# A change to a kernel

A Trainium2 kernel in Tile. Each change is traced through the code before it is run; then its result is given, and at the end why.

## The inputs

From the reference program:

~~~python
D_MODEL = 1024
BATCH = 1
SEQ = 512
DEPTH = 2
DEC_BATCH = 8
DEC_SEQ = 16
PAST_LEN = 128
CHUNK = 64
N_MIXERS = 2
N_A = (DEPTH + 1) // 2
N_B = DEPTH // 2
EPS = 1e-5
EXPAND = 2
D_INNER = EXPAND * D_MODEL
SSM_HEAD_DIM = 64
SSM_HEADS = D_INNER // SSM_HEAD_DIM
SSM_STATE = 128
SSM_GROUPS = 8
HEADS_PER_GROUP = SSM_HEADS // SSM_GROUPS
GN = SSM_GROUPS * SSM_STATE
CONV_WIDTH = 4
CONV_DIM = D_INNER + 2 * GN
SSD_CHUNK = CHUNK
A_PROJ = D_INNER + CONV_DIM + SSM_HEADS
NORM_GROUP = D_INNER // SSM_GROUPS
G_WIDTH = EXPAND * D_MODEL
G_CHUNK = 128
G_GROUPS = 8
G_GROUP_DIM = G_WIDTH // G_GROUPS
B_PROJ = 3 * G_WIDTH
kernel_name = 'hybrid_ssd_gmlp_streaming_step'
_drawn_inputs = setup_inputs
def setup_inputs(seed: int = 0) -> dict:
    key = jax.random.key(seed)
    ks = jax.random.split(key, 20)
    f32 = jnp.float32
    def nrm(k, shape, scale):
        return scale * jax.random.normal(k, shape, f32)
    x_prompt = nrm(ks[0], (BATCH, SEQ, D_MODEL), 1.0)
    x_sample = nrm(ks[1], (DEC_BATCH, DEC_SEQ, D_MODEL), 1.0)
    cache_conv = nrm(ks[2], (N_A, DEC_BATCH, CONV_WIDTH - 1, CONV_DIM), 1.0)
    state_ssm = nrm(ks[3], (N_A, DEC_BATCH, SSM_HEADS, SSM_HEAD_DIM, SSM_STATE), 0.1)
    norm_w = 1.0 + nrm(ks[4], (DEPTH, D_MODEL), 0.1)
    final_norm_w = 1.0 + nrm(ks[5], (D_MODEL,), 0.1)
    a_w_in = nrm(ks[6], (N_A, D_MODEL, A_PROJ), D_MODEL ** -0.5)
    a_conv_w = nrm(ks[7], (N_A, CONV_WIDTH, CONV_DIM), CONV_WIDTH ** -0.5)
    a_conv_b = nrm(ks[8], (N_A, CONV_DIM), 0.02)
    dt0 = jnp.exp(jax.random.uniform(ks[9], (N_A, SSM_HEADS), f32, math.log(1e-3), math.log(1e-1)))
    a_dt_bias = dt0 + jnp.log(-jnp.expm1(-dt0))
    a_log = jnp.log(jax.random.uniform(ks[10], (N_A, SSM_HEADS), f32, 1.0, 16.0))
    a_d = 1.0 + nrm(ks[11], (N_A, SSM_HEADS), 0.1)
    a_norm_w = 1.0 + nrm(ks[12], (N_A, D_INNER), 0.1)
    a_w_out = nrm(ks[13], (N_A, D_INNER, D_MODEL), D_INNER ** -0.5)
    b_w_in = nrm(ks[14], (N_B, D_MODEL, B_PROJ), D_MODEL ** -0.5)
    b_ln_w = 1.0 + nrm(ks[15], (N_B, G_WIDTH), 0.1)
    b_ln_b = nrm(ks[16], (N_B, G_WIDTH), 0.02)
    b_w_sp = nrm(ks[17], (N_B, G_GROUPS, G_CHUNK, G_CHUNK), G_CHUNK ** -0.5)
    b_b_sp = 1.0 + nrm(ks[18], (N_B, G_GROUPS, G_CHUNK), 0.1)
    b_w_out = nrm(ks[19], (N_B, G_WIDTH, D_MODEL), G_WIDTH ** -0.5)
    return {'x_prompt': x_prompt, 'x_sample': x_sample,
            'cache_conv': cache_conv, 'state_ssm': state_ssm,
            'norm_w': norm_w, 'final_norm_w': final_norm_w,
            'a_w_in': a_w_in, 'a_conv_w': a_conv_w, 'a_conv_b': a_conv_b,
            'a_dt_bias': a_dt_bias, 'a_log': a_log, 'a_d': a_d,
            'a_norm_w': a_norm_w, 'a_w_out': a_w_out,
            'b_w_in': b_w_in, 'b_ln_w': b_ln_w, 'b_ln_b': b_ln_b,
            'b_w_sp': b_w_sp, 'b_b_sp': b_b_sp, 'b_w_out': b_w_out}
def setup_inputs(seed=0):
    import zlib
    import numpy as np
    out = dict(_drawn_inputs(seed))
    spreads = {}
    factors = {'b_ln_b': 2.911}
    for name, (base, spread) in spreads.items():
        noise = np.random.default_rng([zlib.crc32(name.encode()), seed]).standard_normal(out[name].shape)
        drawn = base * np.exp(spread * noise) if base else spread * noise
        out[name] = __import__('jax').numpy.asarray(drawn.astype(out[name].dtype))
    for name, factor in factors.items():
        out[name] = (out[name] * factor).astype(out[name].dtype)
    return out
~~~

## The kernel

This version passes the check below.

~~~python
from collections import deque
from contextlib import ExitStack
import concourse.bass as bass
import concourse.tile as tile
from concourse import mybir
from concourse._compat import with_exitstack
F32 = mybir.dt.float32
F32R = mybir.dt.float32r
I32 = mybir.dt.int32
AF = mybir.ActivationFunctionType
ALU = mybir.AluOpType
PSUM = bass.MemoryType.PSUM
P = 128
D = 1024
NT = 640
TT = 5
KD = D // P
HEADS = 32
GROUPS = 8
EPS = 1e-5
STEP = (-2 ** (-13 / 27), 2 ** (-4 / 9), -2 ** (-1 / 3))
SEED = 0x5EF9B8AF - 2 ** 31
HALVES = ((0, 384), (384, 640))
_C = {}
_off = 0
for _n, _w in (("nw0", 8), ("ident", 128), ("dtb", 32), ("alog", 32), ("sel", 32), ("blk", 8),
               ("triP", 128), ("triS", 128), ("sufP", 128), ("sufS", 128),
               ("convw", 128), ("convb", 32), ("dskip", 16), ("anw", 16), ("lnw", 16), ("lnb", 16)):
    _C[_n] = (_off, _off + _w)
    _off += _w
NCST = _off
NCST1 = _C["triP"][0]
@with_exitstack
def hybrid_step(ctx: ExitStack, tc: tile.TileContext, xin, xT0, cst, wdt, cache, wA, wAo, h0in, wB, wBv, wBo,
                lnwb, spc, bsp, nwb, y_out, nconv_out, sspP_out, sspS_out, v_out):
    nc = tc.nc
    V, S, G, T = nc.vector, nc.scalar, nc.gpsimd, nc.tensor
    const = ctx.enter_context(tc.tile_pool(name="const", bufs=1))
    wpool = ctx.enter_context(tc.tile_pool(name="wpool", bufs=3))
    npool = ctx.enter_context(tc.tile_pool(name="npool", bufs=1))
    small = ctx.enter_context(tc.tile_pool(name="small", bufs=4))
    ps_in = ctx.enter_context(tc.tile_pool(name="ps_in", bufs=2, space=PSUM))
    ps_m = ctx.enter_context(tc.tile_pool(name="ps_m", bufs=2, space=PSUM))
    ps_y = ctx.enter_context(tc.tile_pool(name="ps_y", bufs=2, space=PSUM))
    ps_op = ctx.enter_context(tc.tile_pool(name="ps_op", bufs=2, space=PSUM))
    h1 = const.tile([P, TT, D], F32, name="h1")
    csb = const.tile([P, NCST], F32, name="csb")
    ones = const.tile([P, P], F32, name="ones")
    V.memset(ones, 1.0)
    S.activation(small.tile([P, 1], F32, name="pre"), ones[:, 0:1], AF.Exp)
    def C(n):
        a, b = _C[n]
        return csb[:, a:b]
    ident, triP, triS = C("ident"), C("triP"), C("triS")
    def mm(out, lhsT, rhs, start=True, stop=True):
        T.matmul(out, lhsT=lhsT, rhs=rhs, start=start, stop=stop)
    def rsqrt(src, eps, n, src2=None):
        x = small.tile([P, n], F32, name="rx", tag="rx")
        r = small.tile([P, n], F32, name="rr", tag="rr")
        t = small.tile([P, n], F32, name="rt", tag="rt")
        if src2 is None:
            V.tensor_scalar(x, src, eps, None, ALU.add)
        else:
            V.scalar_tensor_tensor(x, src, eps, src2, ALU.add, ALU.add)
        V.tensor_scalar(r.bitcast(I32), x.bitcast(I32), 1, None, ALU.logical_shift_right)
        V.tensor_scalar(r.bitcast(I32), r.bitcast(I32), -1.0, float(0x5F3759DF if n > 1 else SEED), ALU.mult, ALU.add)
        for k in range(3):
            if n > 1:
                V.tensor_tensor(out=t, in0=r, in1=r, op=ALU.mult)
                V.scalar_tensor_tensor(t, t, -0.5, x, ALU.mult, ALU.mult)
                V.scalar_tensor_tensor(r, t, 1.5, r, ALU.add, ALU.mult)
            else:
                V.scalar_tensor_tensor(t, r, r, x, ALU.mult, ALU.mult)
                V.scalar_tensor_tensor(r, t, -3 * STEP[k] ** 2, r, ALU.add, ALU.mult)
        return r
    def wsplit(eng, pool, src, scale=None):
        raw = (pool or wpool).tile([P, 1024], F32, name="raw", tag="raw", bufs=2)
        nc.sync.dma_start(out=raw, in_=src)
        H = wpool.tile([P, 1024], F32R, name="wh", tag="wh", bufs=4)
        L = wpool.tile([P, 1024], F32R, name="wl", tag="wl", bufs=4)
        if scale is None:
            S.copy(out=H, in_=raw)
            eng.tensor_tensor(out=L, in0=raw, in1=H.bitcast(F32), op=ALU.subtract)
        else:
            S.activation(H, raw, AF.Identity, scale=scale)
            V.scalar_tensor_tensor(L, raw, scale, H.bitcast(F32), ALU.mult, ALU.subtract)
        return H, L
    class Stream:
        def __init__(self, srcs, ahead):
            self.srcs, self.ahead, self.got, self.n, self.pools = srcs, ahead, [], 0, {}
        def fill(self, ahead):
            while len(self.got) < min(len(self.srcs), self.n + ahead):
                i = len(self.got)
                self.got.append(wsplit(G if i in on_pool else V, self.pools.get(i), *self.srcs[i]))
        def first(self, n, between):
            raw = wpool.tile([P, 1024], F32, name="raw", tag="raw", bufs=2)
            H = wpool.tile([P, 1024], F32R, name="wh", tag="wh", bufs=4)
            L = wpool.tile([P, 1024], F32R, name="wl", tag="wl", bufs=4)
            for i in range(n):
                sl = slice(i * 1024 // n, (i + 1) * 1024 // n)
                nc.sync.dma_start(out=raw[:, sl], in_=self.srcs[0][0][:, sl])
                between(i)
                S.copy(out=H[:, sl], in_=raw[:, sl])
                V.tensor_tensor(out=L[:, sl], in0=raw[:, sl], in1=H[:, sl].bitcast(F32), op=ALU.subtract)
            self.got.append(None)
            self.n = 1
            return H, L
        def next(self, ahead=None):
            self.fill(1 + (self.ahead if ahead is None else ahead))
            r = self.got[self.n]
            self.got[self.n] = None
            self.n += 1
            return r
    def norm_tiles():
        xH = npool.tile([P, KD, NT], F32R, name="xH", tag="xH")
        xL = npool.tile([P, KD, NT], F32R, name="xL", tag="xL")
        return xH, xL
    def norm_first(zp, rb):
        xH, xL = norm_tiles()
        xt = zp.tile([P, KD, NT], F32, name="xt")
        nc.sync.dma_start(out=csb[:, :8], in_=cst[:, :8])
        nc.sync.dma_start(out=xt[:, 0, :], in_=xT0[0])
        dw = zp.tile([P, KD, HEADS], F32, name="dw")
        nc.sync.dma_start(out=dw, in_=wdt)
        dHL = zp.tile([P, KD, 2, HEADS], F32R, name="dHL")
        S.copy(out=dHL[:, :, 0], in_=dw)
        V.tensor_tensor(out=dHL[:, :, 1], in0=dw, in1=dHL[:, :, 0].bitcast(F32), op=ALU.subtract)
        W = stream.first(2, lambda i: [nc.sync.dma_start(out=xt[:, k, :], in_=xT0[k]) for k in ((1,), range(2, KD))[i]])
        nc.sync.dma_start(out=csb[:, 8:NCST1], in_=cst[:, 8:NCST1])
        acc = [zp.tile([P, NT], F32, name=f"sqa{i}") for i in range(2)]
        for k in range(KD):
            w = C("nw0")[:, k:k + 1]
            S.activation(xH[:, k, :], xt[:, k, :], AF.Identity, scale=w)
            V.scalar_tensor_tensor(xL[:, k, :], xt[:, k, :], w, xH[:, k, :].bitcast(F32), ALU.mult, ALU.subtract)
        stream.fill(1)
        warm = ps_op.tile([P, 512], F32, name="warm", tag="op")
        for _ in range(13):
            mm(warm[:, :P], ones, ones)
        pdt, px0 = [[pool.tile([P, 512], F32, name="pin", tag=tag)[:, :b - a] for a, b in HALVES]
                    for pool, tag in ((ps_y, "y"), (ps_in, "in"))]
        def dt_step(k):
            lw = dHL[:, k].rearrange("p a h -> p (a h)")
            for (a, b), o in zip(HALVES, pdt):
                mm(o[:64], lw, xH[:, k, a:b], start=(k == 0), stop=False)
                mm(o[:64], lw, xL[:, k, a:b], start=False, stop=(k == KD - 1))
        dt_step(0)
        for k in range(KD):
            if k + 1 < KD:
                dt_step(k + 1)
            for h in range(2):
                in_proj_step(W, (xH, xL), px0[h], h, k)
        dtT = zp.tile([64, NT], F32, name="dtT")
        for (a, b), o in zip(HALVES, pdt):
            S.copy(out=dtT[:, a:b], in_=o[:64])
        for k in range(KD):
            if k < 2:
                S.activation(acc[k], xt[:, k, :], AF.Square, scale=1.0 / 32)
            else:
                S.activation(xt[:, k, :], xt[:, k, :], AF.Square, scale=1.0 / 32)
                (V if k % 2 else G).tensor_tensor(out=acc[k % 2], in0=acc[k % 2], in1=xt[:, k, :], op=ALU.add)
        V.tensor_tensor(out=acc[0], in0=acc[0], in1=acc[1], op=ALU.add)
        rs = small.tile([P, TT], F32, name="rs0")
        def fin():
            pms = ps_m.tile([P, TT], F32, name="pms", tag="m")
            for t in range(TT):
                mm(pms[:, t:t + 1], acc[0][:, t * P:(t + 1) * P], ones[:, 0:1])
            V.tensor_copy(rs, rsqrt(pms, EPS, TT))
            ptd = ps_m.tile([P, TT, HEADS], F32, name="ptd", tag="m")
            for t in range(TT):
                mm(ptd[:, t, :], dtT[:, t * P:(t + 1) * P], C("sel")[:64])
            return ptd
        def half(a, b):
            pb = ps_m.tile([P, 512], F32, name="pb", tag="m")
            for t in range(a // P, b // P):
                dg = zp.tile([P, P], F32, name="dg", tag="dg", bufs=2)
                V.tensor_scalar(dg, ident, rs[:, t:t + 1], None, ALU.mult)
                mm(pb[:, t * P - a:(t + 1) * P - a], ones, dg)
            S.copy(out=rb[:, a:b], in_=pb[:, :b - a])
        return (xH, xL), px0, rs, fin, half
    def norm_tile(t, zp, nwt):
        ss = small.tile([P, 1], F32, name="ss")
        xs = zp.tile([P, D], F32, name=f"xs{t}")
        S.activation(xs, h1[:, t, :], AF.Square, scale=1.0 / 32, accum_out=ss)
        rs = rsqrt(ss, EPS, 1)
        V.scalar_tensor_tensor(xs, h1[:, t, :], rs, nwt, ALU.mult, ALU.mult)
        return xs
    def norm_transpose(xHL, t, xs):
        xH, xL = xHL
        tsl = slice(t * P, (t + 1) * P)
        for kk in range(2):
            pt = ps_y.tile([P, 4, P], F32, name="pt", tag="y")
            for k in range(4):
                T.transpose(out=pt[:, k, :], in_=xs[:, (4 * kk + k) * P:(4 * kk + k + 1) * P], identity=ident)
            hv = xH[:, 4 * kk:4 * kk + 4, tsl]
            S.copy(out=hv, in_=pt)
            V.tensor_tensor(out=xL[:, 4 * kk:4 * kk + 4, tsl], in0=pt, in1=hv.bitcast(F32), op=ALU.subtract)
    def in_proj_step(W, xT, o, h, k):
        (wH, wL), (xH, xL) = W, xT
        a, b = HALVES[h]
        ks = slice(k * P, (k + 1) * P)
        mm(o, wH[:, ks], xH[:, k, a:b], start=(k == 0), stop=False)
        mm(o, wH[:, ks], xL[:, k, a:b], start=False, stop=False)
        mm(o, wL[:, ks], xH[:, k, a:b], start=False, stop=(k == KD - 1))
    def token_sums(sq):
        ps = ps_m.tile([P, NT // 4], F32, name="pss", tag="m")
        sv = sq.rearrange("p (t j c) -> p j t c", j=4, c=32)
        for j in range(4):
            mm(ps[32 * j:32 * j + 32].rearrange("p (t c) -> p t c", c=32), ones[:, 0:32], sv[:, j])
        tr = small.tile([P, NT // 4], F32, name="tr", tag="tr", bufs=1)
        V.transpose(out=tr, in_=ps)
        return tr.rearrange("p (t c) -> p t c", c=32)[:, :, 0]
    side = deque()
    def pump(n=1):
        for _ in range(min(n, len(side))):
            side.popleft()()
    def in_proj(W, xT, pool=None, tag="in", at=(1, 3, 5, 7, 9, 11, 13)):
        outs = []
        for h, (a, b) in enumerate(HALVES):
            o = (pool or ps_in).tile([P, 512], F32, name="pin", tag=tag)[:, :b - a]
            outs.append(o)
            for k in range(KD):
                in_proj_step(W, xT, o, h, k)
                if 8 * h + k in at:
                    pump()
        return outs
    def out_proj(Ws, ys, acc, pieces=range(2 * TT), banks="oyoyoyoyoy", after=None, at=(1, 3)):
        for p in pieces:
            t, dh = p // 2, p % 2
            tsl = slice(t * P, (t + 1) * P)
            dsl = slice(dh * 512, (dh + 1) * 512)
            ps = bank(banks[p], "pop")
            n = len(ys)
            for i in range(n):
                (wH, wL), (yH, yL) = Ws[i], ys[i]
                mm(ps, yH[:, tsl], wH[:, dsl], start=(i == 0), stop=False)
                mm(ps, yL[:, tsl], wH[:, dsl], start=False, stop=False)
                mm(ps, yH[:, tsl], wL[:, dsl], start=False, stop=(i == n - 1))
            acc(ps, t, dsl)
            if after is not None:
                after(t, dsl, dh)
            if p in at:
                pump()
    def bank(b, n):
        return {"o": ps_op, "y": ps_y, "m": ps_m}[b].tile([P, 512], F32, name=n, tag={"o": "op"}.get(b, b))
    def split(dst_pool, src, tag, bufs=1):
        y = dst_pool.tile([P, 2, NT], F32R, name="yHL", tag=tag, bufs=bufs)
        S.copy(out=y[:, 0], in_=src)
        V.tensor_tensor(out=y[:, 1], in0=src, in1=y[:, 0].bitcast(F32), op=ALU.subtract)
        return y[:, 0], y[:, 1]
    def wo(g):
        return [(wAo[f], C("anw")[:, f:f + 1]) for f in (2 * g, 2 * g + 1)]
    units, names = [], []
    for g in range(GROUPS):
        part = [("x0", wA[16 + 2 * g]), ("x1", wA[17 + 2 * g])] if g != 1 else []
        part += [("B", wA[32 + g]), ("C", wA[40 + g]), ("z0", wA[2 * g])]
        if 0 < g < GROUPS - 1:
            part += [("o",) + w for w in wo(g - 1)]
        part.append(("z1", wA[2 * g + 1]))
        if g == 0:
            part += [("x0", wA[18]), ("x1", wA[19])]
        names += [p[0] for p in part]
        units += [p[1:] for p in part]
    units += wo(GROUPS - 2) + wo(GROUPS - 1)
    units += [(wBv[i],) for i in range(16)]
    for g in range(GROUPS):
        units += [(wB[f],) for f in (2 * g, 16 + 2 * g)]
        if 0 < g < GROUPS - 1:
            units += [(wBo[f],) for f in (2 * g - 2, 2 * g - 1)]
        units += [(wB[f],) for f in (2 * g + 1, 17 + 2 * g)]
    units += [(wBo[f],) for f in (12, 13, 14, 15)]
    on_pool = {3, 4, 5, 6} | {i for i, n in enumerate(names) if n in ("C","z0")}
    stream = Stream(units, 2)
    with ExitStack() as ca:
        ap = ca.enter_context(tc.tile_pool(name="ap", bufs=1))
        w1 = ca.enter_context(tc.tile_pool(name="w1", bufs=2))
        cp = ExitStack()
        pp = cp.enter_context(tc.tile_pool(name="pp", bufs=1))
        rb = ap.tile([P, NT], F32, name="rb")
        xT, px0, rs, norm_fin, norm_half = norm_first(pp, rb)
        ptds = []
        side.append(lambda: ptds.append(norm_fin()))
        side += [lambda h=h: norm_half(*h) for h in HALVES]
        px1 = in_proj(stream.next(), xT, ps_op, "op", at=(2, 10, 12))
        ptd = ptds[0]
        nc.sync.dma_start(out=csb[:, NCST1:], in_=cst[:, NCST1:])
        cw = ap.tile([P, 160], F32, name="cw")
        V.tensor_scalar(cw, csb[:, _C["convw"][0]:_C["convb"][1]], 0.5, None, ALU.mult)
        nea = ap.tile([P, HEADS], F32, name="nea")
        S.activation(nea, C("alog"), AF.Exp)
        xr = pp.tile([P, TT, HEADS], F32, name="xr")
        for t in range(TT):
            V.scalar_tensor_tensor(xr[:, t], ptd[:, t], rs[:, t:t + 1], C("dtb"), ALU.mult, ALU.add)
        u = pp.tile([P, TT, HEADS], F32, name="u")
        V.scalar_tensor_tensor(u, xr, -1.0, xr, ALU.mult, ALU.min)
        S.activation(u, u, AF.Exp)
        z = pp.tile([P, TT, HEADS], F32, name="z")
        V.tensor_scalar(z, u, 2.0, None, ALU.add)
        V.reciprocal(out=z, in_=z)
        V.tensor_tensor(out=z, in0=u, in1=z, op=ALU.mult)
        z2 = pp.tile([P, TT, HEADS], F32, name="z2")
        V.tensor_tensor(out=z2, in0=z, in1=z, op=ALU.mult)
        V.tensor_scalar(u, z2, 1.0 / 17, None, ALU.mult)
        for d in (15, 13, 11, 9, 7, 5, 3):
            V.scalar_tensor_tensor(u, u, 1.0 / d, z2, ALU.add, ALU.mult)
        V.tensor_scalar(z, z, 2.0, None, ALU.mult)
        V.scalar_tensor_tensor(u, u, 1.0, z, ALU.add, ALU.mult)
        dt = ap.tile([P, TT, HEADS], F32, name="dt")
        V.scalar_tensor_tensor(dt, xr, 0.0, u, ALU.max, ALU.add)
        dtA = pp.tile([P, TT, HEADS], F32, name="dtA")
        V.scalar_tensor_tensor(dtA, dt, -1.0, nea.rearrange("p (o h) -> p o h", o=1).broadcast_to([P, TT, HEADS]),
                               ALU.mult, ALU.mult)
        la = ap.tile([P, TT, HEADS], F32, name="la")
        esu = ap.tile([P, TT, HEADS], F32, name="esu")
        elt = ap.tile([P, HEADS], F32, name="elt")
        etot = ap.tile([P, 12, HEADS], F32, name="etot")
        V.tensor_copy(etot[:, 0:4, :], dtA[:, 0:4, :])
        V.tensor_tensor(out=etot[:, 4:12, :], in0=dtA[:, 4:5, :].broadcast_to([P, 8, HEADS]),
                        in1=C("blk").rearrange("p (b o) -> p b o", o=1).broadcast_to([P, 8, HEADS]), op=ALU.mult)
        dram = ca.enter_context(tc.tile_pool(name="dram", bufs=1, space=bass.MemoryType.DRAM))
        laT = pp.tile([HEADS, 2, NT], F32, name="laT")
        laD = dram.tile([HEADS, 2, NT], F32, name="laD")
        def cum_sums():
            pla = ps_m.tile([P, 2, TT, HEADS], F32, name="pla", tag="m")
            for t in range(TT):
                mm(pla[:, 0, t, :], triS if t == 4 else triP, dtA[:, t, :])
                mm(pla[:, 1, t, :], C("sufS") if t == 4 else C("sufP"), dtA[:, t, :])
            S.copy(out=la, in_=pla[:, 0])
            S.activation(esu, pla[:, 1], AF.Exp)
            S.activation(elt, la[:, 4, :], AF.Exp)
            ptot = ps_op.tile([P, 12, HEADS], F32, name="ptot", tag="op")
            mm(ptot, ones, etot)
            S.activation(etot, ptot, AF.Exp)
        def by_heads(a, b):
            plt = ps_y.tile([HEADS, 512], F32, name="plt", tag="y")
            for t in range(a // P, b // P):
                T.transpose(out=plt[:, t * P - a:(t + 1) * P - a], in_=la[:, t, :], identity=ident)
            S.copy(out=laT[:, 0, a:b], in_=plt[:, :b - a])
            if b == NT:
                S.activation(laT[:, 1], laT[:, 0], AF.Exp)
                nc.sync.dma_start(out=laD, in_=laT)
        def conv_io(g):
            cch = w1.tile([P, 4, 8, 3], F32, name="cch", tag="cch")
            nc.sync.dma_start(out=cch, in_=cache[g])
            return cch, w1.tile([P, 4, 9, 3], F32, name="nconv", tag="nconv")
        def conv_tile(o0, o1, ft, j, cch, nconv):
            xp = w1.tile([P, 667], F32, name="xp", tag="xp")
            xps = xp[:, 515:667].rearrange("p (b j) -> p b j", j=19)
            G.memset(xp[:, 0:3], 0.0)
            G.tensor_copy(out=xps[:, :, 0:3], in_=cch[:, j])
            V.tensor_tensor(out=xp[:, 3:387], in0=o0, in1=rb[:, 0:384], op=ALU.mult)
            V.tensor_tensor(out=xp[:, 387:515], in0=o1[:, 0:128], in1=rb[:, 384:512], op=ALU.mult)
            V.tensor_tensor(out=xps[:, :, 3:19], in0=o1[:, 128:256].rearrange("p (b j) -> p b j", j=16),
                            in1=rb[:, 512:640].rearrange("p (b j) -> p b j", j=16), op=ALU.mult)
            G.tensor_copy(out=nconv[:, j, 0, :], in_=xp[:, 512:515])
            G.tensor_copy(out=nconv[:, j, 1:9, :], in_=xps[:, :, 16:19])
            acc = w1.tile([P, 667], F32, name="acc", tag="acc")
            S.activation(acc[:, 0:664], xp[:, 0:664], AF.Identity, scale=cw[:, 4 * ft:4 * ft + 1],
                         bias=cw[:, 128 + ft:129 + ft])
            for k in range(1, 4):
                V.scalar_tensor_tensor(acc[:, 0:664], xp[:, k:k + 664], cw[:, 4 * ft + k:4 * ft + k + 1], acc[:, 0:664],
                                       ALU.mult, ALU.add)
            xc = w1.tile([P, NT], F32, name="xc", tag="xc", bufs=5)
            accs = acc[:, 515:667].rearrange("p (b j) -> p b j", j=19)[:, :, 0:16]
            xcs = xc[:, 512:].rearrange("p (b j) -> p b j", j=16)
            for o, a in ((xc[:, :512], acc[:, :512]), (xcs, accs)):
                S.activation(o, a, AF.Tanh)
                V.scalar_tensor_tensor(o, o, 1.0, a, ALU.add, ALU.mult)
            return xc
        cio = conv_io(0)
        pB = in_proj(stream.next(), xT, ps_y, "y")
        xcs = [conv_tile(*o, ft, j, *cio) for j, (o, ft) in enumerate(((px0, 0), (px1, 1), (pB, 16)))]
        side += [cum_sums] + [lambda h=h: by_heads(*h) for h in HALVES]
        pC = in_proj(stream.next(), xT, at=(2, 9, 11))
        pump(9)
        cz = ap.tile([P, 4, 2, 2, 16], F32, name="cz")
        V.memset(cz, 0.0)
        cp.close()
        wk = ca.enter_context(tc.tile_pool(name="wk", bufs=2))
        xcs.append(conv_tile(*pC, 24, 3, *cio))
        pend = {}
        for g in range(GROUPS):
            last = g == GROUPS - 1
            hsl = slice(4 * g, 4 * g + 4)
            if g > 1:
                cio = conv_io(g)
                xcs = [conv_tile(*in_proj(stream.next(), xT), 2 * g, 0, *cio)]
                side.append(pss_)
                xcs.append(conv_tile(*in_proj(stream.next(), xT, at=(9,)), 2 * g + 1, 1, *cio))
                pump(9)
            h0 = []
            for i in range(2):
                h_ = wk.tile([P, 4, 4, 64], F32, name="h0", tag="h0", bufs=2)
                nc.sync.dma_start(out=h_, in_=h0in[g, i])
                h0.append(h_)
            xdt = wk.tile([P, TT, 4, 64], F32, name="xdt", tag="xdt", bufs=1)
            xw = wk.tile([P, TT, 4, 64], F32, name="xw", tag="xw", bufs=1)
            Bt = wk.tile([P, TT, P], F32, name="Bt", tag="Bt", bufs=1)
            def to_tokens(j, ta, tb):
                n = tb - ta
                tp = ps_y.tile([P, n, P], F32, name="tp", tag="y")
                for t in range(ta, tb):
                    T.transpose(out=tp[:, t - ta, :], in_=xcs[j][:, t * P:(t + 1) * P], identity=ident)
                if j == 2:
                    S.copy(out=Bt[:, ta:tb, :], in_=tp)
                    if tb == TT:
                        stack_sample()
                else:
                    xv = tp.rearrange("p t (r q) -> p t r q", q=64)
                    h_ = slice(4 * g + 2 * j, 4 * g + 2 * j + 2)
                    r_ = slice(2 * j, 2 * j + 2)
                    dv = dt[:, ta:tb, h_].rearrange("p t (r o) -> p t r o", o=1).broadcast_to([P, n, 2, 64])
                    V.tensor_tensor(out=xdt[:, ta:tb, r_], in0=xv, in1=dv, op=ALU.mult)
                    ev = esu[:, ta:tb, h_].rearrange("p t (r o) -> p t r o", o=1).broadcast_to([P, n, 2, 64])
                    G.tensor_tensor(out=xw[:, ta:tb, r_], in0=xdt[:, ta:tb, r_], in1=ev, op=ALU.mult)
            stk = wk.tile([P, 4, 384], F32R, name="stk", tag="stk", bufs=1)
            stkf = stk.bitcast(F32)
            def stack_sample():
                hl = wk.tile([P, 2, 384], F32R, name="hl", tag="CBm", bufs=1)
                xv, Bv = xw[:, 4].rearrange("p r q -> p (r q)"), Bt[:, 4, :]
                S.copy(out=hl[:, 0, 256:], in_=Bv)
                V.tensor_tensor(out=hl[:, 1, 256:], in0=Bv, in1=hl[:, 0, 256:].bitcast(F32), op=ALU.subtract)
                S.copy(out=hl[:, 0, :256], in_=xv)
                V.tensor_tensor(out=hl[:, 1, :256], in0=xv, in1=hl[:, 0, :256].bitcast(F32), op=ALU.subtract)
                d = dram.tile([P, 2, 384], F32, name="dhl", tag="dhl", bufs=2)
                nc.sync.dma_start(out=d, in_=hl.bitcast(F32))
                dv = d.rearrange("(b s t) c f -> s c t b f", s=2, t=16)
                for s2 in range(2):
                    for c, (xc_, bc) in enumerate(((0, 0), (0, 1), (1, 0), (1, 1))):
                        ps = slice(64 * s2 + 16 * c, 64 * s2 + 16 * c + 16)
                        if xc_ == bc:
                            nc.sync.dma_start(out=stkf[ps], in_=dv[s2, bc])
                        else:
                            nc.sync.dma_start(out=stkf[ps, :, :256], in_=dv[s2, xc_, :, :, :256])
                            nc.sync.dma_start(out=stkf[ps, :, 256:], in_=dv[s2, bc, :, :, 256:])
            Es = {}
            def decay(r):
                h = 4 * g + r
                E_ = Es[r] = wk.tile([P, TT, P], F32, name="E", tag="E", bufs=4)
                nc.sync.dma_start(out=E_.rearrange("p t q -> p (t q)"), in_=laD[h:h + 1, 0, :].broadcast_to([P, NT]))
                for t in range(TT):
                    S.activation(E_[:, t, :], E_[:, t, :], AF.Relu, bias=la[:, t, h:h + 1], scale=-1.0)
                S.activation(E_, E_, AF.Exp, scale=-1.0)
            def queue(j, *rs):
                side.extend([lambda s_=s_: to_tokens(j, *s_) for s_ in ((0, 4), (4, 5))])
                for r in rs:
                    decay(r)
            if g:
                queue(0, *(() if g == 1 else (0,)))
                o = in_proj(stream.next(), xT, ps_m, "m", at=(3, 7, 11, 14))
                xcs.append(conv_tile(*o, 16 + g, 2, *cio))
                queue(1, *(() if g == 1 else (1,)))
                o = in_proj(stream.next(), xT, at=(3, 7, 11, 14))
                xcs.append(conv_tile(*o, 24 + g, 3, *cio))
                queue(2, *((0, 1, 2, 3) if g == 1 else (2, 3)))
            else:
                queue(0, 0)
                queue(1, 1)
                queue(2, 2, 3)
            x0, x1, Bf, Cf = xcs
            if g == 1:
                side.append(pss_)
            xs_ = (x0, x1)
            nc.sync.dma_start(out=nconv_out[g], in_=cio[1])
            def gate_in(at):
                zr = wk.tile([P, NT], F32, name="zr", tag="zr", bufs=2)
                for (a, b), o in zip(HALVES, in_proj(stream.next(), xT, at=at)):
                    V.tensor_tensor(out=zr[:, a:b], in0=o, in1=rb[:, a:b], op=ALU.mult)
                return zr
            zrs = [gate_in((1, 4, 7, 10, 12, 14) if g == 0 else (2, 6, 10, 14))]
            if g == 0:
                zrs.append(gate_in(()))
                for t in range(TT):
                    nc.sync.dma_start(out=h1[:, t, :], in_=xin[t])
            hs = wk.tile([P, 4, 4, 64], F32, name="hs", tag="hs", bufs=1)
            def prompt_states(t2):
                st = ps_op.tile([P, 2, 4, 64], F32, name="st", tag="op")
                for t in (2 * t2, 2 * t2 + 1):
                    mm(st[:, t % 2], Bt[:, t, :], xw[:, t])
                for t in (2 * t2, 2 * t2 + 1):
                    if t == 0:
                        S.copy(out=hs[:, 0], in_=st[:, 0])
                    else:
                        ev = etot[:, t, hsl].rearrange("p (r o) -> p r o", o=1).broadcast_to([P, 4, 64])
                        V.tensor_tensor(out=hs[:, t], in0=hs[:, t - 1], in1=ev, op=ALU.mult)
                        V.tensor_tensor(out=hs[:, t], in0=st[:, t % 2], in1=hs[:, t], op=ALU.add)
                if t2:
                    nc.sync.dma_start(out=sspP_out[g], in_=hs[:, 3])
            yss = wk.tile([P, 4, 64], F32, name="yss", tag="yss", bufs=1)
            def old_states():
                Cs = Cf[:, 512:640].rearrange("p (q e j) -> p q e j", q=4, e=2)
                for e in range(2):
                    V.tensor_copy(cz[:, :, e, e, :], Cs[:, :, e, :])
                yq = ps_op.tile([P, 4, 64], F32, name="yq", tag="op")
                for e in range(2):
                    for q in range(4):
                        mm(yq[32 * q:32 * q + 32], cz[:, q, e].rearrange("p a j -> p (a j)"),
                           h0[q // 2][:, (2 * q + e) % 4], start=(e == 0), stop=(e == 1))
                V.tensor_tensor(out=yss, in0=yq, in1=elt[:, hsl].rearrange("p (r o) -> p r o", o=1).broadcast_to([P, 4, 64]),
                                op=ALU.mult)
                for b in range(8):
                    hv = h0[b // 4][:, b % 4]
                    ev = etot[:, 4 + b, hsl].rearrange("p (r o) -> p r o", o=1).broadcast_to([P, 4, 64])
                    G.tensor_tensor(out=hv, in0=hv, in1=ev, op=ALU.mult)
            CBm = wk.tile([P, TT, P], F32, name="CBm", tag="CBm", bufs=1)
            def cb_prompt():
                cb = ps_m.tile([P, 4, P], F32, name="cb", tag="m")
                for t in range(4):
                    mm(cb[:, t, :], Bf[:, t * P:(t + 1) * P], Cf[:, t * P:(t + 1) * P])
                V.tensor_tensor(out=CBm[:, 0:4, :], in0=cb,
                                in1=triP.rearrange("p (o t) -> p o t", o=1).broadcast_to([P, 4, P]), op=ALU.mult)
            def cb_sample():
                cb = ps_m.tile([P, P], F32, name="cb4", tag="m")
                mm(cb, Bf[:, 512:640], Cf[:, 512:640])
                V.tensor_tensor(out=CBm[:, 4, :], in0=cb, in1=triS, op=ALU.mult)
            ssd = [lambda: prompt_states(0), old_states, cb_prompt, lambda: prompt_states(1), cb_sample]
            if 0 < g < GROUPS - 1:
                Wo = [stream.next(), stream.next()]
                some = lambda a, b: out_proj(Wo, *pend[g - 1], range(a, b), "yyomoooyoo")
                ssd[0]()
                some(0, 1)
                ssd[1]()
                ssd[2]()
                some(1, 2)
                ssd[3]()
                ssd[4]()
                some(2, 5)
            elif last:
                side.extend(ssd)
                zrs.append(gate_in((1, 3, 5, 7, 9, 11, 13)))
                pump(9)
            else:
                side.extend(ssd)
                xin1 = in_proj(stream.next(), xT, at=(1, 3, 5, 8, 10))
                pump(9)
                cio1 = conv_io(1)
            ys = []
            def mask(i):
                for e in range(2):
                    (G if i and (last or e) else V).tensor_tensor(out=Es[2 * i + e], in0=Es[2 * i + e], in1=CBm, op=ALU.mult)
            def pair(i):
                Ms = [Es[2 * i], Es[2 * i + 1]]
                yA = ps_y.tile([P, 512], F32, name="yA", tag="y")
                yB = ps_y.tile([P, 512], F32, name="yB", tag="y")
                ela = wk.tile([P, 384], F32, name="ela", tag="ela", bufs=1)
                for e in range(2):
                    h = 4 * g + 2 * i + e
                    nc.sync.dma_start(out=ela[64 * e:64 * e + 64], in_=laD[h:h + 1, 1, 128:512].broadcast_to([64, 384]))
                for t in range(1, 4):
                    mm(yB[:, t * P:(t + 1) * P], hs[:, t - 1, 2 * i:2 * i + 2, :], Cf[:, t * P:(t + 1) * P])
                mm(yB[:, 0:P], yss[:, 2 * i:2 * i + 2, :], ident, stop=False)
                for e in range(2):
                    mm(yB[64 * e:64 * e + 64, 0:P], xdt[:, 4, 2 * i + e, :], Ms[e][:, 4, :], start=False)
                for t in range(4):
                    for e in range(2):
                        mm(yA[64 * e:64 * e + 64, t * P:(t + 1) * P], xdt[:, t, 2 * i + e, :], Ms[e][:, t, :])
                V.tensor_tensor(out=ela, in0=yB[:, 128:512], in1=ela, op=ALU.mult)
                y = wk.tile([P, NT], F32, name="y", tag="y", bufs=2)
                dsk = C("dskip")[:, 2 * g + i:2 * g + i + 1]
                V.scalar_tensor_tensor(y[:, 512:640], xs_[i][:, 512:640], dsk, yB[:, 0:128], ALU.mult, ALU.add)
                V.scalar_tensor_tensor(y[:, 0:512], xs_[i][:, 0:512], dsk, yA, ALU.mult, ALU.add)
                V.tensor_tensor(out=y[:, 128:512], in0=y[:, 128:512], in1=ela, op=ALU.add)
                ys.append(y)
            def new_states(i, g=g, h0=h0, stk=stk):
                st = [ps_m.tile([P, 2, 4, 64], F32, name="st2", tag="m") for _ in range(2)]
                for q in range(2):
                    for e in range(2):
                        ps = slice(64 * e, 64 * e + 64)
                        mm(st[e][:, q], stk[ps, 2 * i + q, 256:], stk[ps, 2 * i + q, :256])
                hv = h0[i].rearrange("p (q e) r c -> p e q r c", e=2)
                for e in range(2):
                    V.tensor_tensor(out=hv[:, e], in0=st[e], in1=hv[:, e], op=ALU.add)
                nc.sync.dma_start(out=sspS_out[g, i], in_=h0[i])
            yHL = []
            def gate(i):
                y, zr = ys[i], zrs[i]
                th = wk.tile([P, NT], F32, name="th", tag="E", bufs=4)
                S.activation(th, zr, AF.Tanh, scale=0.5)
                V.scalar_tensor_tensor(th, th, 1.0, zr, ALU.add, ALU.mult)
                V.tensor_tensor(out=y, in0=y, in1=th, op=ALU.mult)
                yHL.append(split(npool, y, "xHxL"[2 * i:2 * i + 2]) if last else split(wk, y, f"yg{i}"))
                S.activation(y, y, AF.Square, scale=1.0 / 16)
            def pss_(g=g, ys=ys, yHL=yHL):
                rg = rsqrt(token_sums(ys[0]), 4 * EPS, TT)
                def acc(ps, t, dsl):
                    V.scalar_tensor_tensor(h1[:, t, dsl], ps, rg[:, t:t + 1], h1[:, t, dsl], ALU.mult, ALU.add)
                pend[g] = (yHL, acc)
            states = [lambda q=q, f=new_states: f(q) for q in range(2)]
            mask(0)
            pair(0)
            mask(1)
            if g == 0:
                nxcs = [conv_tile(*xin1, 2, 0, *cio1)]
                side.extend(states)
                nxcs.append(conv_tile(*in_proj(stream.next(), xT, at=(1, 15)), 3, 1, *cio1))
                pair(1)
                gate(0)
                gate(1)
            elif not last:
                some(5, 10)
                pair(1)
                gate(0)
                side.extend(states)
                zrs.append(gate_in((3, 10)))
                pump(9)
                gate(1)
            else:
                gate(0)
                Wo = [stream.next(), stream.next()]
                side.extend(states)
                out_proj(Wo, *pend[g - 1], range(0, 4), "ooyo", at=(0, 3))
                pair(1)
                gate(1)
                out_proj(Wo, *pend.pop(g - 1), range(4, 10))
            V.tensor_tensor(out=ys[0], in0=ys[0], in1=ys[1], op=ALU.add)
            if g == 0:
                xcs, cio = nxcs, cio1
        pss_()
    out_proj([stream.next(), stream.next()], *pend.pop(GROUPS - 1))
    with ExitStack() as cb_:
        bp = cb_.enter_context(tc.tile_pool(name="bp", bufs=1))
        hT = hH, hL = norm_tiles()
        rsb = bp.tile([P, 8, 2, P], F32, name="rsb")
        def row_sums(q, g4):
            pr = ps_m.tile([P, 4, P], F32, name="pr", tag="m")
            mm(pr, ones, spt[:, q, 4 * g4:4 * g4 + 4, :])
            S.copy(out=rsb[:, 4 * g4:4 * g4 + 4, q, :], in_=pr)
        v = bp.tile([P, TT, 4, 512], F32, name="v", tag="v")
        st6 = bp.tile([P, TT, 4, 6], F32, name="st6")
        def v_tile(Wv, vb, t, mid=lambda: None):
            tsl = slice(t * P, (t + 1) * P)
            ps = bank("oomm"[(vb * TT + t) % 4], "pv")
            for k in range(KD):
                wH, wL = Wv[k // 2]
                ws = slice((k % 2) * 512, (k % 2) * 512 + 512)
                mm(ps, hH[:, k, tsl], wH[:, ws], start=(k == 0), stop=False)
                mm(ps, hL[:, k, tsl], wH[:, ws], start=False, stop=False)
                mm(ps, hH[:, k, tsl], wL[:, ws], start=False, stop=(k == KD - 1))
                if k == 3:
                    mid()
                if t == 4 and k % 2:
                    stream.fill(k // 2 + 1)
            S.activation(v[:, t, vb, :], ps, AF.Gelu)
            V.bn_stats(out=st6[:, t, vb, :], in_=v[:, t, vb, :])
            if vb == 3:
                mv = small.tile([P, 2], F32, name="mv")
                V.bn_aggr(out=mv, in_=st6[:, t])
                rs = rsqrt(mv[:, 1:2], EPS, 1)
                for q in range(4):
                    V.tensor_scalar(v[:, t, q, :], v[:, t, q, :], mv[:, 0:1], rs, ALU.subtract, ALU.mult)
        cv = ExitStack()
        rpool = cv.enter_context(tc.tile_pool(name="rpool", bufs=2))
        stream.pools.update({stream.n + i: rpool for i in range(16) if i % 4 > 1})
        with tc.tile_pool(name="xsp", bufs=1) as xsp:
            nw1 = xsp.tile([P, D], F32, name="nw1")
            nc.sync.dma_start(out=nw1, in_=nwb[0])
            Wv = [stream.next(0) for _ in range(4)]
            spt = bp.tile([P, 2, 8, P], F32, name="spt")
            nc.sync.dma_start(out=spt, in_=spc)
            bsb = bp.tile([P, 8, 2, P], F32, name="bsb")
            nc.sync.dma_start(out=bsb, in_=bsp)
            G.memset(spt[64:128, 0, :, 0:64], 0.0)
            fnw_sb = bp.tile([P, D], F32, name="fnw_sb")
            nc.sync.dma_start(out=fnw_sb, in_=nwb[1])
            xss = [norm_tile(t, xsp, nw1) for t in range(2)]
            norm_transpose(hT, 0, xss[0])
            row_sums(0, 0)
            row_sums(0, 1)
            def next_norm(t):
                norm_transpose(hT, t, xss[t])
                if t + 1 < TT:
                    xss.append(norm_tile(t + 1, xsp, nw1))
            for t in range(TT):
                v_tile(Wv, 0, t, (lambda: next_norm(t + 1)) if t + 1 < TT else lambda: None)
        for vb in range(1, 4):
            Wv = [stream.next(0) for _ in range(4)]
            for t in range(TT):
                v_tile(Wv, vb, t)
                if vb == 2 and t < 2:
                    row_sums(1, t)
        cv.close()
        wk = cb_.enter_context(tc.tile_pool(name="wkb", bufs=2))
        def accB(ps, t, dsl):
            V.scalar_tensor_tensor(h1[:, t, dsl], ps, 0.5, h1[:, t, dsl], ALU.mult, ALU.add)
        prev = []
        for g in range(GROUPS):
            yHL = []
            for i in range(2):
                f = 2 * g + i
                if i and 0 < g < GROUPS - 1:
                    out_proj([stream.next(), stream.next()], prev, accB, banks="oommoommoo")
                uu = wk.tile([P, NT], F32, name="uu", tag="uu", bufs=2)
                for (a, b), o in zip(HALVES, in_proj(stream.next(), hT)):
                    S.activation(uu[:, a:b], o, AF.Gelu)
                th = wk.tile([P, NT], F32, name="thb", tag="thb", bufs=1)
                for (a, b), o in zip(HALVES, in_proj(stream.next(), hT)):
                    S.activation(th[:, a:b], o, AF.Tanh, scale=0.5)
                    V.scalar_tensor_tensor(th[:, a:b], th[:, a:b], 1.0, o, ALU.add, ALU.mult)
                V.tensor_tensor(out=uu, in0=uu, in1=th, op=ALU.mult)
                sp = ps_y.tile([P, 4, P], F32, name="sp", tag="y")
                sq = ps_y.tile([P, P], F32, name="sq", tag="y")
                vc = slice((f % 4) * P, (f % 4) * P + P)
                for t in range(4):
                    mm(sp[:, t, :], v[:, t, f // 4, vc], spt[:, 0, g, :])
                mm(sq, v[:, 4, f // 4, vc], spt[:, 1, g, :])
                lw, lb = C("lnw")[:, f:f + 1], C("lnb")[:, f:f + 1]
                qb = wk.tile([P, 2, P], F32, name="qb", tag="qb", bufs=1)
                V.scalar_tensor_tensor(qb, rsb[:, g], lb, bsb[:, g], ALU.mult, ALU.add)
                sb = wk.tile([P, TT, P], F32, name="sb", tag="sb", bufs=1)
                V.scalar_tensor_tensor(sb[:, 0:4], sp, lw, qb[:, 0:1, :].broadcast_to([P, 4, P]), ALU.mult, ALU.add)
                V.scalar_tensor_tensor(sb[:, 4], sq, lw, qb[:, 1, :], ALU.mult, ALU.add)
                if g < 4:
                    vb, vs = f // 2, slice((f % 2) * 256, (f % 2) * 256 + 256)
                    lwb = wk.tile([P, 2, 256], F32, name="lwb", tag="lwb", bufs=1)
                    nc.sync.dma_start(out=lwb, in_=lnwb[vb, :, :, vs])
                    G.tensor_tensor(out=lwb[:, 0], in0=v[:, 4, vb, vs], in1=lwb[:, 0], op=ALU.mult)
                    G.tensor_tensor(out=lwb[:, 0], in0=lwb[:, 0], in1=lwb[:, 1], op=ALU.add)
                    nc.sync.dma_start(out=v_out[:, vb, vs], in_=lwb[:, 0])
                y = uu
                V.tensor_tensor(out=y, in0=uu, in1=sb.rearrange("p a b -> p (a b)"), op=ALU.mult)
                yHL.append(split(wk, y, "yh", 4))
            prev2, prev = prev, yHL
        oo = bp.tile([P, TT, D], F32, name="oo", tag="v")
        ssf = bp.tile([P, TT, 2], F32, name="ssf")
        def final(t, dsl, dh):
            o = oo[:, t]
            S.activation(o[:, dsl], h1[:, t, dsl], AF.Square, scale=1.0 / 32, accum_out=ssf[:, t, dh:dh + 1])
            G.tensor_tensor(out=h1[:, t, dsl], in0=h1[:, t, dsl], in1=fnw_sb[:, dsl], op=ALU.mult)
            if dh == 0:
                return
            r = rsqrt(ssf[:, t, 0:1], EPS, 1, ssf[:, t, 1:2])
            for d in (slice(0, 512), slice(512, 1024)):
                if t >= TT - 2 and d.start:
                    V.tensor_scalar(h1[:, t, d], h1[:, t, d], r, None, ALU.mult)
                else:
                    S.activation(h1[:, t, d], h1[:, t, d], AF.Identity, scale=r)
                nc.sync.dma_start(out=y_out[t, :, d], in_=h1[:, t, d])
        banks = "oommoommoo"
        out_proj([stream.next(), stream.next()], prev2, accB, banks=banks)
        out_proj([stream.next(), stream.next()], prev, accB, banks=banks, after=final)
def _layout(i):
    import numpy as np
    f32 = np.float32
    ac = np.ascontiguousarray
    x = np.concatenate([i["x_prompt"].reshape(512, D), i["x_sample"].reshape(128, D)], 0).reshape(TT, P, D)
    c = np.zeros((P, NCST), f32)
    def put(n, a):
        c[:a.shape[0], _C[n][0]:_C[n][1]] = a
    p = np.arange(P)
    same = (p[:, None] // 16) == (p[None, :] // 16)
    put("ident", np.eye(P, dtype=f32))
    put("triP", (p[:, None] <= p[None, :]).astype(f32))
    put("triS", ((p[:, None] <= p[None, :]) & same).astype(f32))
    put("sufP", (p[:, None] > p[None, :]).astype(f32))
    put("sufS", ((p[:, None] > p[None, :]) & same).astype(f32))
    put("blk", ((p[:, None] // 16) == np.arange(8)[None, :]).astype(f32))
    put("sel", (np.arange(64)[:, None] % 32 == np.arange(32)[None, :]).astype(f32))
    put("nw0", i["norm_w"][0].reshape(KD, P).T)
    put("alog", np.broadcast_to(i["a_log"][0][None, :], (P, HEADS)))
    put("dtb", np.broadcast_to(i["a_dt_bias"][0][None, :], (P, HEADS)))
    put("convw", i["a_conv_w"][0].reshape(4, 32, P).transpose(2, 1, 0).reshape(P, 128))
    put("convb", i["a_conv_b"][0].reshape(32, P).T)
    put("dskip", np.repeat(i["a_d"][0], 64).reshape(16, P).T)
    put("anw", i["a_norm_w"][0].reshape(16, P).T)
    put("lnw", i["b_ln_w"][0].reshape(16, P).T)
    put("lnb", i["b_ln_b"][0].reshape(16, P).T)
    order = np.array([[2 * g, 2 * g + 1, 16 + g, 24 + g] for g in range(GROUPS)])
    cache = i["cache_conv"][0].reshape(8, 3, 32, P).transpose(2, 3, 0, 1)[order].transpose(0, 2, 1, 3, 4)
    def ftiles(w):
        n = w.shape[1] // P
        return w.reshape(KD, P, n, P).transpose(2, 1, 0, 3).reshape(n, P, 1024)
    wA = i["a_w_in"][0]
    h0 = i["state_ssm"][0].reshape(2, 4, GROUPS, 4, 64, P).transpose(2, 0, 5, 1, 3, 4)
    wB = i["b_w_in"][0]
    wBuz = np.concatenate([wB[:, :2048], wB[:, 4096:]], 1)
    wBv = wB[:, 2048:4096].reshape(4, 2, P, 4, 512).transpose(3, 0, 2, 1, 4).reshape(16, P, 1024)
    lnwb = np.stack([i["b_ln_w"][0].reshape(4, 512), i["b_ln_b"][0].reshape(4, 512)], 1)
    lnwb = np.broadcast_to(lnwb[:, None], (4, P, 2, 512))
    wsp = i["b_w_sp"][0]
    spc = np.zeros((P, 2, 8, P), f32)
    spc[:, 0] = wsp.transpose(2, 0, 1)
    ws = wsp[:, :16, :16].transpose(2, 0, 1)
    for b in range(8):
        spc[16 * b:16 * b + 16, 1, :, 16 * b:16 * b + 16] = ws
    bsp = np.stack([i["b_b_sp"][0], np.tile(i["b_b_sp"][0][:, :16], (1, 8))], 1)
    bsp = np.broadcast_to(bsp[None], (P, 8, 2, P))
    nwb = np.broadcast_to(np.stack([i["norm_w"][1], i["final_norm_w"]])[:, None, :], (2, P, D))
    return {k: ac(a) for k, a in dict(
        xin=x, xT0=x.reshape(NT, D).T.reshape(KD, P, NT), cst=c, wdt=wA[:, 6144:].reshape(KD, P, HEADS).transpose(1, 0, 2), cache=cache, wA=ftiles(wA[:, :6144]), wAo=i["a_w_out"][0].reshape(16, P, D), h0in=h0,
        wB=ftiles(wBuz), wBv=wBv, wBo=i["b_w_out"][0].reshape(16, P, D), lnwb=lnwb, spc=spc, bsp=bsp, nwb=nwb).items()}
_OUTS = [("y", (TT, P, D)), ("nconv", (GROUPS, P, 4, 9, 3)), ("sspP", (GROUPS, P, 4, 64)),
         ("sspS", (GROUPS, 2, P, 4, 4, 64)), ("vs", (P, 4, 512))]
def kernel(**inputs):
    import numpy as np
    import concourse.bacc as _bacc
    import concourse.tile as _tile
    from concourse import mybir as _mybir
    from concourse.bass_utils import run_bass_kernel_spmd as _run
    arrays = _layout({k: np.asarray(a) for k, a in inputs.items()})
    nc = _bacc.Bacc("TRN2", target_bir_lowering=False, num_devices=1)
    args = [nc.dram_tensor(n, a.shape, _mybir.dt.from_np(a.dtype), kind="ExternalInput").ap() for n, a in arrays.items()]
    for n, shape in _OUTS:
        args.append(nc.dram_tensor("out_" + n, shape, F32, kind="ExternalOutput").ap())
    with _tile.TileContext(nc) as tc, tc.manual_schedule(engines={_mybir.EngineType.PE}):
        hybrid_step(tc, *args)
    r = _run(nc, [arrays], core_ids=[0]).results[0]
    y, nconv, sspP, sspS, vs = (np.asarray(r["out_" + n]) for n, _ in _OUTS)
    y = y.reshape(NT, D)
    order = np.array([[2 * g, 2 * g + 1, 16 + g, 24 + g] for g in range(GROUPS)])
    raw = np.empty((9, 3, 32, P), np.float32)
    raw[:, :, order] = nconv.transpose(3, 4, 0, 2, 1)
    nconv = raw.reshape(9, 3, 4096)
    sspP = sspP.transpose(0, 2, 3, 1).reshape(1, 1, HEADS, 64, P)
    sspS = sspS.transpose(1, 3, 0, 4, 5, 2).reshape(1, 8, HEADS, 64, P)
    ac = np.ascontiguousarray
    return (ac(y[:512].reshape(1, 512, D)), ac(y[512:].reshape(8, 16, D)), ac(nconv[0:1][None]), ac(sspP),
            ac(nconv[1:][None]), ac(sspS), ac(vs.reshape(1, 8, 16, 2048)))
~~~

## The check

Each version is built for the chip and then run in the instruction-level simulator with its race detector on. The run must end, and the outputs must be finite and agree with the reference within bounds. A version can fail by a data race, a semaphore race, a deadlock, NaN or inf, wrong values, a read of memory that it has not written, or a refusal by the build. The simulator fills memory that was never written with NaN and refuses most reads of bytes that still belong to an earlier tile. Tile gives a tile its slot at its first write; tiles of one tag take their slots in the order in which the code first writes them, while other ready work may be reordered; a deadlock over slots is found when the kernel is built.

## Change 1, to the kernel above

~~~diff
--- before.py
+++ after.py
@@ -242,13 +242,17 @@
                 pump()
     def bank(b, n):
         return {"o": ps_op, "y": ps_y, "m": ps_m}[b].tile([P, 512], F32, name=n, tag={"o": "op"}.get(b, b))
-    def split(dst_pool, src, tag, bufs=1):
-        y = dst_pool.tile([P, 2, NT], F32R, name="yHL", tag=tag, bufs=bufs)
-        S.copy(out=y[:, 0], in_=src)
-        V.tensor_tensor(out=y[:, 1], in0=src, in1=y[:, 0].bitcast(F32), op=ALU.subtract)
+    def split(dst_pool, src, tag, scale=None):
+        y = dst_pool.tile([P, 2, NT], F32R, name="yHL", tag=tag, bufs=1)
+        if scale is None:
+            S.copy(out=y[:, 0], in_=src)
+            V.tensor_tensor(out=y[:, 1], in0=src, in1=y[:, 0].bitcast(F32), op=ALU.subtract)
+        else:
+            S.activation(y[:, 0], src, AF.Identity, scale=scale)
+            V.scalar_tensor_tensor(y[:, 1], src, scale, y[:, 0].bitcast(F32), ALU.mult, ALU.subtract)
         return y[:, 0], y[:, 1]
     def wo(g):
-        return [(wAo[f], C("anw")[:, f:f + 1]) for f in (2 * g, 2 * g + 1)]
+        return [(wAo[f],) for f in (2 * g, 2 * g + 1)]
     units, names = [], []
     for g in range(GROUPS):
         part = [("x0", wA[16 + 2 * g]), ("x1", wA[17 + 2 * g])] if g != 1 else []
@@ -577,7 +581,8 @@
                 S.activation(th, zr, AF.Tanh, scale=0.5)
                 V.scalar_tensor_tensor(th, th, 1.0, zr, ALU.add, ALU.mult)
                 V.tensor_tensor(out=y, in0=y, in1=th, op=ALU.mult)
-                yHL.append(split(npool, y, "xHxL"[2 * i:2 * i + 2]) if last else split(wk, y, f"yg{i}"))
+                w = C("anw")[:, 2 * g + i:2 * g + i + 1]
+                yHL.append(split(npool, y, "xHxL"[2 * i:2 * i + 2], w) if last else split(wk, y, f"yg{i}", w))
                 S.activation(y, y, AF.Square, scale=1.0 / 16)
             def pss_(g=g, ys=ys, yHL=yHL):
                 rg = rsqrt(token_sums(ys[0]), 4 * EPS, TT)
@@ -729,7 +734,7 @@
                 return
             r = rsqrt(ssf[:, t, 0:1], EPS, 1, ssf[:, t, 1:2])
             for d in (slice(0, 512), slice(512, 1024)):
-                if t >= TT - 2 and d.start:
+                if t == TT - 1 and d.start:
                     V.tensor_scalar(h1[:, t, d], h1[:, t, d], r, None, ALU.mult)
                 else:
                     S.activation(h1[:, t, d], h1[:, t, d], AF.Identity, scale=r)
~~~

### Trace

1. The hunks, in order.
   - `split` loses its `bufs` parameter. Its fourth parameter is now `scale=None`, and the tile is always taken with `bufs=1`. A new branch writes y[:, 0] by `S.activation(..., AF.Identity, scale=scale)` and y[:, 1] by `V.scalar_tensor_tensor`.
   - `wo(g)` gives one-element tuples, so `wAo` tiles are no longer multiplied by `anw` in `wsplit`.
   - `gate` takes `w = C("anw")[:, 2g+i]`, shape [128, 1], and passes it as the fourth argument on both branches.
   - `final` gives V the second half only for t = 4, where it was t = 3 and 4.

2. Hunk 2, unit lists. `part += [("o",) + w for w in wo(g - 1)]` yields ("o", wAo[f]), and `units += [p[1:] ...]` yields (wAo[f],). `wsplit(..., *self.srcs[i])` then has scale None, so it runs `S.copy` and `eng.tensor_tensor`. Is the engine legal for these units? `on_pool` holds 3 to 6 and the indices named "C" or "z0". Group 0 has x0, x1, B, C, z0, z1, x0, x1 at 0 to 7, so no "o" unit sits in 3 to 6. The "o" units use V. All operands are SBUF. The number and order of units are unchanged. This closes.

3. Hunk 3, algebra. The weight is per inner feature. Partition p of y for group g, pair i, is feature (2g+i)*128+p, and `put("anw", ...reshape(16, P).T)` places exactly that value in column 2g+i. Row p of `wAo[2g+i]` used the same value before. Moving the factor from the stationary or moving weight to y leaves the product over p the same. Does the norm see the weight? `S.activation(y, y, AF.Square, scale=1.0 / 16)` follows the split and reads y, which the split only reads. So `token_sums(ys[0])` still sums unweighted squares, as before. `rg` multiplies per token at the end. The values agree.

4. Hunk 3, bytes and writers. `anw` lies past `NCST1`, and is written by the DMA `csb[:, NCST1:]` before the first gate. The low part is `src*scale - H`, with H the rounded product, so H + L gives the weighted value to the same order as before. The operands `src`, `scale` and H are SBUF and start at partition 0. The [128, 1] fp32 scalar is legal on both engines. In phase A the tags are "yg0", "yg1" or "xH", "xL", each with bufs 1 before and after. With four arguments now meaning (pool, src, tag, scale), these calls are consistent.

5. Hunk 1, the remaining caller. Phase B has `yHL.append(split(wk, y, "yh", 4))`, and no hunk touches it. The fourth positional argument was `bufs`; it is now `scale`. So 4 arrives as `scale`, and "yh" is allocated with `bufs=1`. Two consequences follow: y is multiplied by 4, and the four slots become one.

6. First consequence alone: `scale is None` is false, so H is round(4y) and L is 4y - H. `accB` adds 0.5 times the product to `h1`. The branch would be four times too strong in `y_out`, which is a finite wrong value, provided the kernel gets built and runs.

7. Second consequence: how many "yh" tiles must be alive? In phase B, g = 0, i = 0 writes tile A0. At g = 0, i = 1 the next split writes tile A1. Both go into `yHL`, which becomes `prev`. The first reader of either outside `split` is `out_proj([...], prev, accB, banks="oommoommoo")` at g = 1, i = 1. By then g = 1, i = 0 has also called split for B0. The passing version needed A0, A1, B0 and B1 and had four slots.

8. With one slot, A0 takes it at its first write. A1's first write, `S.activation(y[:, 0], src, ...)`, must wait for A0's release, which depends on all of A0's accessors. A0's readers outside `split` are the matmuls of that `out_proj`. For piece p = 0: i = 0 issues three matmuls on A0, then i = 1 issues three on A1, and piece 1 returns to A0. The last read of A0 is in piece 9. TensorE is in `manual_schedule`, so its order is as written: piece 9's reads of A0 stand behind piece 0's reads of A1.

9. Could the order be broken by other ready work moving up? The reads of A1 in piece 0 need A1's data, A1's data needs the slot, the slot needs A0's last read in piece 9, and that read follows piece 0's reads of A1 on TensorE, whose matmuls start and complete in program order, as the Trainium skill's TensorE page says. The cycle holds whatever S, V or G do. Does a different tag or pool give A1 room? `wk` is "wkb" with bufs=2, but the call names `bufs=1` explicitly, and the tag "yh" is shared by all sixteen tiles. Nothing opens the cycle.

10. Could something earlier in the trace refuse 4 as an integer scale? `V.tensor_scalar(..., 1, None, ...)` already takes an integer immediate, and an Identity activation with a number as scale has the form of the passing `E_` calls with `scale=-1.0`. No refusal follows from the printed lines. Space only shrinks: three slots of 2*640*4 = 5120 bytes go away.

11. Hunk 4. For t = 3 the second half goes to `S.activation(..., AF.Identity, scale=r)`, the form already used for t below 3. `r` is [128, 1] in SBUF, and `h1` in place is the same bytes. The output DMA follows the write. This closes.

12. Weighing. The phase A rewrite is sound. The untouched phase B caller turns 4 into a scale and leaves one slot for two tiles that one accumulation reads together. The factor of four would show only at run time. The slot cycle is certain on every schedule and is found when the kernel is built, so it should be met first. The forecast is a deadlock over the "yh" slot.

Verdict before the run: it deadlocks (chance of passing: 2 in 100).

### Result

The version deadlocked.

~~~text
DeadlockException: Deadlock detected!
Tile yHL_7586 (needed by I-7587, InstActivation from kernel.py::251) is waiting for a slot of tag 'yh' of pool 'wkb' (bufs=1); all of that tag's slots are held by yHL_7444.
Tile wh_7826 (needed by I-7828, InstTensorCopy from kernel.py::82) is waiting for a slot of tag 'wh' (without tag= or offset=, a tile's tag is its name) of pool 'wpool' (bufs=4); all of that tag's slots are held by wh_7592, wh_7651, wh_7733, wh_7739.
Tile qb_8093 (needed by I-8094, InstTensorScalarPtr from kernel.py::712) is waiting for a slot of tag 'qb' (without tag= or offset=, a tile's tag is its name) of pool 'wkb' (bufs=1); all of that tag's slots are held by qb_7951.
Tile raw_7966 (needed by I-7967, InstDMACopy from kernel.py::78) is waiting for a slot of tag 'raw' (without tag= or offset=, a tile's tag is its name) of pool 'wpool' (bufs=2); all of that tag's slots are held by raw_7824, raw_7883.
If the tiles on a line above must be live at the same time, raise bufs= for their tag or give some of them another tag.
  line 808, in kernel: with _tile.TileContext(nc) as tc, tc.manual_schedule(engines={_mybir.EngineType.PE}):
~~~

## Trying a fix

Steps 5, 8 and 9 found this: yHL_7586, needed by I-7587, waits for the single 'yh' slot (bufs=1) that yHL_7444 holds. A repair must give the phase B caller four slots and no scale, keeping the new scale for `gate`.

~~~diff
--- before.py
+++ after.py
@@ -243,6 +243,6 @@
     def bank(b, n):
         return {"o": ps_op, "y": ps_y, "m": ps_m}[b].tile([P, 512], F32, name=n, tag={"o": "op"}.get(b, b))
-    def split(dst_pool, src, tag, scale=None):
-        y = dst_pool.tile([P, 2, NT], F32R, name="yHL", tag=tag, bufs=1)
+    def split(dst_pool, src, tag, scale=None, bufs=1):
+        y = dst_pool.tile([P, 2, NT], F32R, name="yHL", tag=tag, bufs=bufs)
         if scale is None:
             S.copy(out=y[:, 0], in_=src)
@@ -723,5 +723,5 @@
                 y = uu
                 V.tensor_tensor(out=y, in0=uu, in1=sb.rearrange("p a b -> p (a b)"), op=ALU.mult)
-                yHL.append(split(wk, y, "yh", 4))
+                yHL.append(split(wk, y, "yh", bufs=4))
             prev2, prev = prev, yHL
         oo = bp.tile([P, TT, D], F32, name="oo", tag="v")
~~~

The four 'yh' slots return, so both tiles of `prev` and the next group's tiles fit as in the passing version. Scale is None there, so the factor of 4 goes too. Phase A keeps its weighted split with one slot per tag. Space equals the passing version's. The remaining risk is a fault in the phase A rewrite that the build deadlock hid, such as rounding or scheduling; its algebra and slots close in the trace. Chance of passing: 94 in 100.

The patched version passed the check.

The pass confirms the forecast: with four "yh" slots and scale None in phase B the kernel builds and its outputs agree, though the patched version was not run on a chip. The patch cures the fault and gives up no part of the change. The gate calls pass the weight as `scale`, so no other caller needs mending. The try's "must give the phase B caller four slots" is stricter than the fault: two slots, one for each tile of `prev`, already open the cycle of steps 8 and 9, and four restore the count of the passing version. The moved weight and the final-scaling hunk passed together and were not tested alone.

## Why change 1 failed

The rule that decides is that a tile's first write needs a free slot, and that tiles that must be live at the same time, here the two that every piece of `out_proj` reads in turn, need separate slots. It comes from the check's text and from the message's advice to raise `bufs=`. Before the change, the fourth positional parameter of `split` was `bufs`, so the phase B call got its slots by position alone.

On a chip. The build stops while the instructions are being ordered, so no program exists and nothing reaches a chip.

The trace in hindsight. The forecast was right. Steps 5, 8 and 9 decided it and hold.

Step 7 miscounts where it says that the passing version "needed A0, A1, B0 and B1". At the `out_proj` of g = 1 only A0 and A1 must be live: no matmul before it reads B0, whose first write could wait, and the split for B1 follows it. At the end too, the `out_proj` over `prev2` stands before the one over `prev`, so the splits for `prev` could wait for its slots.

The factor of four in step 6 never ran, because the build stopped first. The patched version removes it along with the cycle, so its pass does not test that step.

To carry over. When a helper's positional parameter is replaced or moved, bind the arguments of every caller anew, including callers outside the diff. If the lost parameter was `bufs`, count the tiles of that tag that must be live together, such as the two that every piece of `out_proj` reads here.
